# A change to a kernel

A Trainium2 kernel in Tile. Each change is traced through the code before it is run; then its result is given, and at the end why.

## The inputs

From the reference program:

~~~python
D_MODEL = 1024
BATCH = 1
SEQ = 256
DEPTH = 2
HEAD_DIM = 64
A_HEADS = 8
A_KV_HEADS = 2
B_GROUPS = ((128, 1), (512, 4), (2048, 16))
B_HEADS_PER_GROUP = 4
B_HEADS = len(B_GROUPS) * B_HEADS_PER_GROUP
GRID_W = 64
ROPE_THETA = 10000.0
Q_BLOCK = 128
N_EXPERTS = 16
N_GROUPS = 4
EXPERTS_PER_GROUP = N_EXPERTS // N_GROUPS
TOP_K = 2
D_EXPERT = 256
LN_EPS = 1e-5
RMS_EPS = 1e-6
DN_ALPHA = (2.0 * DEPTH) ** 0.25
DN_BETA = (8.0 * DEPTH) ** -0.25
A_Q = A_HEADS * HEAD_DIM
A_KV = A_KV_HEADS * HEAD_DIM
B_W = B_HEADS * HEAD_DIM
B_OUT = B_HEADS_PER_GROUP * HEAD_DIM
N_IN = A_Q + 2 * A_KV + 3 * B_W + 2 * D_MODEL
IN_SPLITS = (A_Q, A_Q + A_KV, A_Q + 2 * A_KV, A_Q + 2 * A_KV + B_W,
             A_Q + 2 * A_KV + 2 * B_W, A_Q + 2 * A_KV + 3 * B_W)
N_MEM = 256
N_BRANCH = 4
BRANCH_WIDTH = D_MODEL // N_BRANCH
IN_WIDTH = 9 * BRANCH_WIDTH
RET_HEADS = BRANCH_WIDTH // HEAD_DIM
RET_CHUNK = 128
POOL_WINDOWS = (2, 4, 8, 16)
POOL_GROUPS = len(POOL_WINDOWS)
def setup_inputs(seed=0):
    out = dict(first_inputs(seed))
    for name, value in second_inputs(seed + 1).items():
        if name != "x":
            out[name + "_2"] = value
    return out
def setup_inputs(seed=0):
    import zlib
    import numpy as np
    out = dict(_drawn_inputs(seed))
    spreads = {}
    factors = {'b_ada': 2.77,
     'q_norm_g': 8.0,
     'k_norm_g': 8.0,
     'norm_mem_g_2': 8.0,
     'ret_norm_g_2': 6.711,
     'pool_scale_2': 4.303,
     'na_q_norm_g_2': 8.0,
     'na_k_norm_g_2': 8.0,
     'na_rpb_2': 64.0,
     'mem_q_norm_g_2': 8.0,
     'mem_k_norm_g_2': 8.0,
     'norm_ffn_g_2': 2.978}
    for name, (base, spread) in spreads.items():
        noise = np.random.default_rng([zlib.crc32(name.encode()), seed]).standard_normal(out[name].shape)
        drawn = base * np.exp(spread * noise) if base else spread * noise
        out[name] = __import__('jax').numpy.asarray(drawn.astype(out[name].dtype))
    for name, factor in factors.items():
        out[name] = (out[name] * factor).astype(out[name].dtype)
    return out
~~~

## The kernel

This version passes the check below. Parts that the changes do not touch are left out, as marked.

~~~python
import math
from contextlib import ExitStack
import numpy as np
import concourse.bass as bass
import concourse.tile as tile
from concourse import mybir
F = mybir.dt.float32
R = mybir.dt.float32r
I32 = mybir.dt.int32
AF = mybir.ActivationFunctionType
OP = mybir.AluOpType
AX = mybir.AxisListType
DEPTH = 2
D = 1024
S = 256
NE = 16
FF = 2816
ALPHA = (2.0 * DEPTH) ** 0.25
LN_EPS = 1e-5
RMS_EPS = 1e-6
SLOPES = [2.0 ** (-8.0 * (h + 1) / 12) for h in range(12)]
TU = ((0, 2, 4, 6), ())
TJ = ((0, 1, 2, 3), ())
NB8, NRAW, NHL, NT2, NZ1 = 9, 4, 6, 6, 4
CV_C = 0
CV_BADA = 8
CV_PSC = CV_BADA + 96
CV_RET = CV_PSC + 4
CV_NAQ = CV_RET + 4
CV_NAK = CV_NAQ + 2
CV_MQ = CV_NAK + 2
CV_MK = CV_MQ + 2
CV_N = CV_MK + 2
class Block:
    def __init__(self, net, src, nk):
        self.net, self.r, self.nk = net, net.raw(src), nk
        self.parts = [None, None]
    def hi(self, i):
        net = self.net
        h = net.wh.tile([128, 1024], R, name="whi", tag="whi")
        net.nc.scalar.copy(h, self.r[:, i * 1024:(i + 1) * 1024])
        self.parts[i] = h
    def lo(self, i):
        net, h = self.net, self.parts[i]
        l = net.wl.tile([128, 1024], R, name="wlo", tag="wlo")
        net.nc.vector.tensor_sub(l, self.r[:, i * 1024:(i + 1) * 1024], h.bitcast(F))
        self.parts[i] = (h, l)
    def split(self, i):
        self.hi(i)
        self.lo(i)
    def __call__(self, k, cs):
        n = self.nk // 2
        nc_ = 2048 // self.nk
        h, l = self.parts[k // n]
        o = (k % n) * nc_
        sl = slice(o + cs.start, o + cs.stop)
        return h[:, sl], l[:, sl]
class Chain:
    def __init__(self, net, banks, lnr, xo, z, gain=None):
        self.net, self.nc, self.banks, self.lnr, self.xo, self.zo, self.gain = net, net.nc, banks, lnr, xo, z, gain
        self.sm = net.small([128, 4], "ln_sm", 4)
        self.u = net.sm.tile([128, D], F, name="y", tag="z1", bufs=NZ1)
    def y(self, x, g, alpha):
        nc, u = self.nc, self.u
        for h in range(2):
            hs = slice(h * 512, (h + 1) * 512)
            m = self.net.t2([128, 512], name="gm")
            nc.vector.tensor_mul(m, self.banks[h], g[:, hs])
            nc.vector.scalar_tensor_tensor(u[:, hs], x[:, hs], float(alpha), m, op0=OP.mult, op1=OP.add,
                                           accum_out=self.sm[:, h:h + 1])
        self.nmu = self.net.small([128, 1], "ln_nmu", 4)
        nc.vector.tensor_scalar(self.nmu, self.sm[:, 0:1], self.sm[:, 1:2], -1.0 / D, op0=OP.add, op1=OP.mult)
    def sq1(self):
        self.q = self.net.small([128, 1], "ln_q", 4)
        self.nc.scalar.activation(self.xo, self.u, AF.Square, bias=self.nmu, accum_out=self.q)
    def r1(self):
        self.rs = self.net.rstd(self.q, 1, LN_EPS, 1.0 / D)
    def s1(self):
        self.nc.vector.scalar_tensor_tensor(self.u, self.u, self.nmu, self.lnr[:, 0], op0=OP.add, op1=OP.mult)
    def stats(self):
        nc = self.nc
        st = self.net.small([128, 2, 6], "ln_st", 3)
        self.mv = self.net.small([128, 2], "ln_mv", 4)
        for h in range(2):
            nc.vector.bn_stats(st[:, h], self.banks[h])
        nc.vector.bn_aggr(self.mv, st)
        self.rs = self.net.rstd(self.mv[:, 1:2], 1, LN_EPS)
    def s1b(self):
        for h in range(2):
            hs = slice(h * 512, (h + 1) * 512)
            self.nc.vector.scalar_tensor_tensor(self.u[:, hs], self.banks[h], self.mv[:, 0:1], self.lnr[:, 0, hs],
                                                op0=OP.subtract, op1=OP.mult)
    def s2(self):
        self.nc.vector.scalar_tensor_tensor(self.xo, self.u, self.rs, self.lnr[:, 1], op0=OP.mult, op1=OP.add,
                                            accum_out=self.sm[:, 2:3])
    def sq2(self):
        nc = self.nc
        self.q = self.net.small([128, 1], "ln_q", 4)
        if self.gain is None:
            self.nmu = self.net.small([128, 1], "ln_nmu", 4)
            nc.vector.tensor_scalar_mul(self.nmu, self.sm[:, 2:3], -1.0 / D)
            nc.scalar.activation(self.zo, self.xo, AF.Square, bias=self.nmu, accum_out=self.q)
        else:
            nc.scalar.activation(self.zo, self.xo, AF.Square, accum_out=self.q)
    def r2(self):
        self.rs = self.net.rstd(self.q, 1, LN_EPS if self.gain is None else RMS_EPS, 1.0 / D)
    def z(self):
        if self.gain is None:
            self.nc.vector.tensor_scalar(self.zo, self.xo, self.nmu, self.rs, op0=OP.add, op1=OP.mult)
        else:
            self.nc.vector.scalar_tensor_tensor(self.zo, self.xo, self.rs, self.gain, op0=OP.mult, op1=OP.mult)
class Net:
    def __init__(self, tc, a, out, ctx, dbg=None):
# ... lines 114 to 116 left out
        P = lambda name, bufs, **k: ctx.enter_context(tc.tile_pool(name=name, bufs=bufs, **k))
        self.const = P("const", 1)
        self.big = P("big", NB8)
        self.wr = P("wr", NRAW)
        self.wh = P("wh", NHL)
        self.wl = P("wl", NHL)
        self.bg = []
        self.fills = []
        self.pend = None
        self.bg_on = True
        self.dr = P("dr", 1, space=bass.MemoryType.DRAM)
        self.mkv = {}
        self.sm = P("sm", 1)
        self.ps = P("ps", 1, space=bass.MemoryType.PSUM)
    def b8(self, shape, dt=F, name="b8"):
        return self.big.tile(shape, dt, name=name, tag="b8")
    def t2(self, shape, dt=F, name="t2"):
        return self.sm.tile(shape, dt, name=name, tag="t2", bufs=NT2)
    def small(self, shape, name, bufs=2, dt=F):
        return self.sm.tile(shape, dt, name=name, tag=name, bufs=bufs)
    def acc(self, name="acc"):
        return self.ps.tile([128, 512], F, name=name, tag="acc", bufs=4)
    def tp(self, name="tp"):
        return self.ps.tile([128, 512], F, name=name, tag="tp", bufs=2)
    def sb(self, name="sb"):
        return self.ps.tile([128, 512], F, name=name, tag="sb", bufs=2)
    def dbg(self, name, ap):
        if self.dbg_hook:
            self.dbg_hook(self, name, ap)
    def raw(self, src):
        r = self.wr.tile([128, 2048], F, name="wraw", tag="wraw")
        self.nc.sync.dma_start(r, src)
        return r
    def wblk(self, src, nk):
        b = Block(self, src, nk)
        b.split(0)
        b.split(1)
        self.tick()
        return b
    def tick(self):
        if self.bg and self.bg_on:
            self.bg.pop(0)()
    def fill(self, n=1):
        for _ in range(n):
            if self.fills:
                self.fills.pop(0)()
    @staticmethod
    def rows(w, k0, nk, c0, nc_):
        ld = w.shape[1]
        return bass.AP(tensor=w.tensor, offset=w.offset + k0 * 128 * ld + c0,
                       ap=[[ld, 128], [128 * ld, nk], [1, nc_]])
    def mm3(self, ps, l, r, first, last):
        mm = self.nc.tensor.matmul
        mm(ps, l[0], r[0], start=first, stop=False)
        mm(ps, l[0], r[1], start=False, stop=False)
        mm(ps, l[1], r[0], start=False, stop=last)
    def rstd(self, var, n, eps, scale=1.0):
        nc = self.nc
        v = self.small([128, 16], "rs_v", 3)
        r = self.small([128, 16], "rs_r", 4)
        nc.vector.tensor_scalar(v[:, :n], var, scale, eps, op0=OP.mult, op1=OP.add)
        nc.gpsimd.tensor_tensor(r[:, :n], v[:, :n], self.mhalf[:, :n], op=OP.pow)
        return r[:, :n]
    def ln_stats(self, x):
        nc = self.nc
        st = self.small([128, 2, 6], "ln_st", 3)
        mv = self.small([128, 2], "ln_mv", 4)
        for k in range(2):
            nc.vector.bn_stats(st[:, k], x[:, k * 512:(k + 1) * 512])
        nc.vector.bn_aggr(mv, st)
        return mv[:, 0:1], self.rstd(mv[:, 1:2], 1, LN_EPS)
    def head_rstd(self, x, nh):
        nc = self.nc
        sq = self.t2([128, 512], name="sq")
        ss = self.small([128, 16], "ssq", 3)
        nc.scalar.activation(sq[:, :nh * 64], x, AF.Square)
        nc.vector.tensor_reduce(ss[:, :nh], sq[:, :nh * 64].rearrange("p (h d) -> p h d", d=64),
                                axis=AX.X, op=OP.add)
        return self.rstd(ss[:, :nh], nh, RMS_EPS, 1.0 / 64)
    def fm_pair(self):
        return self.b8([128, 8, 256], R, name="fm_hi"), self.b8([128, 8, 256], R, name="fm_lo")
    def to_fm(self, z, t, fm, scale=None, shift=None):
        for b in range(2):
            self.fm_put(self.fm_tr(z, b), t, b, fm, scale, shift)
    def fm_tr(self, z, b, ps=None):
        p = ps or self.tp()
        for i in range(4):
            f = 4 * b + i
            self.nc.tensor.transpose(p[:, i * 128:(i + 1) * 128], z[:, f * 128:(f + 1) * 128], self.ident)
        return p
    def fm_put(self, p, t, b, fm, scale, shift):
        nc = self.nc
        hi, lo = fm
        ts = slice(t * 128, (t + 1) * 128)
        fs = slice(4 * b, 4 * b + 4)
        pv = p.rearrange("p (f w) -> p f w", f=4)
        if scale is not None:
            v = self.t2([128, 4, 128], name="fmv")
            for i in range(4):
                f = 4 * b + i
                if b:
                    nc.vector.tensor_scalar(v[:, i], pv[:, i], scale[:, f:f + 1], shift[:, f:f + 1],
                                            op0=OP.mult, op1=OP.add)
                else:
                    nc.scalar.activation(v[:, i], pv[:, i], AF.Identity,
                                         scale=scale[:, f:f + 1], bias=shift[:, f:f + 1])
            pv = v
        nc.scalar.copy(hi[:, fs, ts], pv)
        nc.vector.tensor_sub(lo[:, fs, ts], pv, hi[:, fs, ts].bitcast(F))
    def proj_tm(self, x, specs, nk=8, by_block=False):
        ws = []
        for srcs, ncol in specs:
            kb = 2048 // ncol
            ws.append([(self.wblk(src, kb) if isinstance(src, bass.AP) else src, n * kb, kb)
                       for n, src in enumerate(srcs)])
        banks = []
        for _, ncol in specs:
            b = self.acc()
            if ncol <= 256 and not by_block:
                banks.append([b[:, t * ncol:(t + 1) * ncol] for t in range(2)])
            else:
                banks.append([b[:, :ncol], self.acc()[:, :ncol]])
        def go(ps, t, ks, get, kb, ncol):
            ts = slice(t * 128, (t + 1) * 128)
            for f in ks:
                self.mm3(ps, (x[0][:, f, ts], x[1][:, f, ts]), get(f % kb, slice(0, ncol)), f == 0, f == nk - 1)
        if by_block:
            for half in range(2):
                for (srcs, ncol), w, bk in zip(specs, ws, banks):
                    for get, k0, kb in w:
                        ks = [k for k in range(k0, k0 + kb) if k // 4 == half]
                        for t in range(2):
                            go(bk[t], t, ks, get, kb, ncol)
            return banks
        for t in range(2):
            for (srcs, ncol), w, bk in zip(specs, ws, banks):
                for get, k0, kb in w:
                    go(bk[t], t, range(k0, k0 + kb), get, kb, ncol)
        return banks
    def fm_bank(self, x, get, col0, nk, nfeat=2):
        ps = self.acc()
        for i in range(nfeat):
            cs = slice(col0 + i * 128, col0 + (i + 1) * 128)
            for k in range(nk):
                self.mm3(ps[:, i * 256:(i + 1) * 256], get(k, cs), (x[0][:, k], x[1][:, k]),
                         k == 0, k == nk - 1)
        return ps
    def exps(self, s, zz, n=2, w=256, inplace=False):
        nc = self.nc
        nm = self.small([128, 4], "sm_nm", 4)
        nc.vector.tensor_reduce(nm[:, :n], s, axis=AX.X, op=OP.max, negate=True)
        p = s if inplace else self.t2([128, n, w], name="prob")
        for i in range(n):
            nc.scalar.activation(p[:, i], s[:, i], AF.Exp, bias=nm[:, i:i + 1], accum_out=zz[i])
        return p
    def heads_out(self, o, rz, nh, t, hi, lo):
        nc = self.nc
        n = self.t2([128, nh, 64], name="on")
        nc.vector.tensor_mul(n, o.rearrange("p (h d) -> p h d", d=64), rz[:, :, None].to_broadcast([128, nh, 64]))
        nf = n.rearrange("p h d -> p (h d)")
        p = self.tp()
        m = nh // 2
        for f in range(m):
            nc.tensor.transpose(p[:, f * 128:(f + 1) * 128], nf[:, f * 128:(f + 1) * 128], self.ident)
        ts = slice(t * 128, (t + 1) * 128)
        self.split_to(hi[:, :, ts], lo[:, :, ts], p[:, :m * 128].rearrange("p (f w) -> p f w", f=m))
    def split_to(self, hi, lo, ps, scale=None):
        nc = self.nc
        if scale is None:
            nc.scalar.copy(hi, ps)
            nc.vector.tensor_sub(lo, ps, hi.bitcast(F))
        else:
            nc.scalar.activation(hi, ps, AF.Copy, scale=scale)
            nc.vector.scalar_tensor_tensor(lo, ps, scale, hi.bitcast(F), op0=OP.mult, op1=OP.subtract)
    def setup(self):
        nc, a = self.nc, self.a
        C = lambda shape, name, dt=F: self.const.tile(shape, dt, name=name)
        self.cv = C([128, CV_N], "cv")
        self.ident = C([128, 128], "ident")
        self.x = self.b8([128, 2, D], name="x")
        nc.sync.dma_start(self.cv, a["cv"])
        nc.gpsimd.dma_start(self.ident, a["k_ident"])
        self.iota = C([128, 128], "iota")
# ... lines 300 to 302 left out
        nc.gpsimd.dma_start(self.gsel, a["k_gsel"])
        self.ones_r = C([128, 128], "ones", R)
        nc.vector.memset(self.ones_r.bitcast(F), 1.0)
        self.ones = self.ones_r.bitcast(F)
        self.mhalf = C([128, 16], "mhalf")
        nc.vector.memset(self.mhalf, -0.5)
        self.cond = C([128, 8], "cond")
        nc.scalar.activation(self.cond, self.cv[:, CV_C:CV_C + 8], AF.Silu)
        self.wrt = C([128, 8, NE], "wrt")
        nc.gpsimd.dma_start(self.wrt, self.rows(a["w_router"], 0, 8, 0, NE))
# ... lines 313 to 315 left out
    def ada_piece(self, l, pc, fin, row=False):
        nc = self.nc
        box = {}
        def load(k):
            if k == 0:
                box["acc"] = self.sm.tile([128, D], F, name="ada_acc", tag="s4b", bufs=2)
                if row:
                    nc.gpsimd.memset(box["acc"], 0.0)
                    nc.gpsimd.dma_start(box["acc"][0:1, :],
                                        bass.AP(tensor=self.a["b_ada"].tensor, offset=l * 6 * D + pc * D,
                                                ap=[[D, 1], [1, D]]))
            return self.raw(self.a["ada"][l, pc * 4 + k])
        def add(k, r):
            acc = box["acc"]
            for i in range(2):
                f = 2 * k + i
                rv = r[:, i * D:(i + 1) * D]
                if f == 0 and not row:
                    nc.vector.tensor_scalar_mul(acc, rv, self.cond[:, 0:1])
                else:
                    nc.vector.scalar_tensor_tensor(acc, rv, self.cond[:, f:f + 1], acc, op0=OP.mult, op1=OP.add)
            if k == 3:
                fin(acc)
        def go(k):
            r = load(k)
            self.settle()
            self.pend = lambda: add(k, r)
        return [lambda k=k: go(k) for k in range(4)]
    def settle(self):
        if self.pend:
            self.pend()
            self.pend = None
    def ada_cols(self, l, acc, dst, f0, n, off, j, plus):
        nc = self.nc
        ps = self.sb()
        for f in range(n):
            nc.tensor.matmul(ps[:, f:f + 1], acc[:, off + f * 128:off + (f + 1) * 128],
                             self.ones[:, 0:1], start=True, stop=True)
        bc = CV_BADA + 48 * l + 8 * j + f0
        nc.vector.scalar_tensor_tensor(dst[:, f0:f0 + n], ps[:, :n], float(plus), self.cv[:, bc:bc + n],
                                       op0=OP.add, op1=OP.add)
    def ada_row(self, acc, scale):
        nc = self.nc
        row = self.small([128, D], "grow", 2)
        for h in range(2):
            ps = self.tp()
            nc.tensor.matmul(ps, self.ones, acc[:, h * 512:(h + 1) * 512], start=True, stop=True)
            nc.scalar.activation(row[:, h * 512:(h + 1) * 512], ps, AF.Copy, scale=float(scale))
        return row
    def ada_mod1(self, l):
        self.mod1 = (self.small([128, 8], "sh1", 2), self.small([128, 8], "sc1", 2))
        sh, sc = self.mod1
        def fin(b, acc):
            self.ada_cols(l, acc, sh, 4 * b, 4, 0, 0, 0)
            self.ada_cols(l, acc, sc, 4 * b, 4, 512, 1, 1)
        return [self.ada_piece(l, b, lambda acc, b=b: fin(b, acc)) for b in range(2)]
    def bcast_row(self, dst, src, off, n):
        self.nc.gpsimd.dma_start(dst, bass.AP(tensor=src.tensor, offset=src.offset + off, ap=[[0, 128], [1, n]]))
    def flush(self, left=0):
        self.bg_on = True
        while len(self.bg) > left:
            self.tick()
        if not self.bg:
            self.settle()
    def block1(self, l):
        nc, a = self.nc, self.a
# ... lines 382 to 385 left out
        sh2, sc2 = self.small([128, 8], "sh2", 2), self.small([128, 8], "sc2", 2)
        nxt = self.ada_mod1(l + 1) if l + 1 < DEPTH else []
        self.bg += self.ada_piece(l, 3, lambda acc: self.ada_cols(l, acc, sh2, 0, 8, 0, 3, 0))
        self.bg += self.ada_piece(l, 4, lambda acc: self.ada_cols(l, acc, sc2, 0, 8, 0, 4, 1))
        self.bg += self.ada_piece(l, 2, lambda acc: m2.update(g1=self.ada_row(acc, 0.5)), True)
        self.bg += self.ada_piece(l, 5, lambda acc: m2.update(g2=self.ada_row(acc, 1.0)), True)
        for st in nxt:
            self.bg += st
        self.mixer(l, self.hT)
        mT = self.mem_fm(l)
        lnr = self.b8([128, 2, D], name="lnrow")
        self.bcast_row(lnr[:, 0], a["ln1_g"][l], 0, D)
        self.bcast_row(lnr[:, 1], a["ln1_b"][l], 0, D)
        banks = self.tm_out(self.mrg, a["wo"][l], 8)
        self.flush(7 if nxt else 0)
        self.settle()
        g1, g2 = m2["g1"], m2["g2"]
        z2 = self.b8([128, 2, D], name="z2")
        self.router_mod(sc2, sh2)
        mem = [Block(self, a["wmkv"][l, i], 4) for i in range(2)]
        gu = [Block(self, a["moe"][l, i], 4) for i in range(2)]
        with self.tc.manual_schedule(engines={mybir.EngineType.DVE, mybir.EngineType.Activation}):
            c = [Chain(self, banks[t], lnr, self.z1(t, name="xm"), z2[:, t]) for t in range(2)]
            xm = [ch.xo for ch in c]
            c0, c1 = c
# ... lines 411 to 413 left out
            c0.r1()
            mem[0].hi(0)
            mem[0].hi(1)
            c0.s2()
            c0.sq2()
            mem[0].lo(0)
            c0.r2()
            mem[0].lo(1)
            c0.z()
            mem[1].hi(0)
            c1.y(x[:, 1], g1, ALPHA)
            zT = self.b8([128, 8, 256], name="zT")
# ... lines 426 to 428 left out
            c1.r1()
            mem[1].lo(0)
            mem[1].hi(1)
            c1.s2()
            c1.sq2()
            mem[1].lo(1)
            c1.r2()
            c1.z()
            self.moe_route(z2, zT, mem, mT, gu, l)
        xb = self.b8([128, 2, D], name="xb")
        for t in range(2):
            nc.scalar.activation(xb[:, t], xm[t], AF.Copy, scale=float(ALPHA))
        self.bg_on = False
        self.moe(l, z2, sc2, sh2, xb, g2, gu)
        self.hT = self.hT2
        self.dbg(f"xf{l}", self.x)
    def after(self, l, banks):
        nc, a = self.nc, self.a
        self.x = self.b8([128, 2, D], name="x")
        nxt = l + 1 < DEPTH
        gain = None if nxt else self.gain_row("norm_mix_g_2", 0)
        sh1, sc1 = self.mod1 if nxt else (None, None)
        pre, lnr = self.pre, self.lnr2
        hT = self.hT2 = self.fm_pair()
        c = [Chain(self, banks[t], lnr, self.x[:, t], self.z1(t, name="z"), gain) for t in range(2)]
        c0, c1 = c
        c0.stats()
        c0.s1b()
        c0.s2()
        c0.sq2()
        c1.stats()
        c0.r2()
        c0.z()
        c1.s1b()
        pre[1].split(0)
        self.fm_put(self.fm_tr(c0.zo, 0), 0, 0, hT, sc1, sh1)
        pre[1].split(1)
        self.fm_put(self.fm_tr(c0.zo, 1), 0, 1, hT, sc1, sh1)
        c1.s2()
        c1.sq2()
        pre[2].split(0)
        c1.r2()
        c1.z()
        pre[2].split(1)
        for b in range(2):
            self.fm_put(self.fm_tr(c1.zo, b), 1, b, hT, sc1, sh1)
    def first(self):
        nc, a, x = self.nc, self.a, self.x
        p0, p1 = self.ada_mod1(0)
        sh1, sc1 = self.mod1
        self.hT = self.fm_pair()
        for k, st in enumerate(p0):
            st()
            if k < 2:
                nc.sync.dma_start(x[:, k], a["x"][0, k * 128:(k + 1) * 128])
        zs = []
        for t in range(2):
            z = self.z1(t, name="z")
            mu, rs = self.ln_stats(x[:, t])
            nc.vector.tensor_scalar(z, x[:, t], mu, rs, op0=OP.subtract, op1=OP.mult)
            zs.append(z)
        w = a["win"][0]
        for b in range(2):
            ps = [self.fm_tr(zs[t], b) for t in range(2)]
            if b:
                for st in p1:
                    st()
            self.settle()
            for t in range(2):
                self.fm_put(ps[t], t, b, self.hT, sc1, sh1)
            if b == 0:
                w0, w2 = self.wblk(w[0], 4), self.wblk(w[2], 8)
        w1 = self.wblk(w[1], 4)
        self.rope_tables(0)
        v = self.t2([128, 128], name="tril_in")
        nc.gpsimd.dma_start(v, a["k_tril"])
        nc.gpsimd.tensor_copy(self.tril, v)
        self.qkv = self.proj_tm(self.hT, [([w0, w1], 512), ([w2], 256)], by_block=True)
    def z1(self, t, name):
        return self.sm.tile([128, D], F, name=name, tag="z1", bufs=NZ1)
    def tm_out(self, x, srcs, nk):
        banks = [[self.acc() for _ in range(2)] for _ in range(2)]
        nb = nk // 2
        def go(t, b, get):
            ts = slice(t * 128, (t + 1) * 128)
            for k in range(2):
                f = 2 * b + k
                for h in range(2):
                    self.mm3(banks[t][h], (x[0](f)[:, ts], x[1](f)[:, ts]),
                             get(k, slice(h * 512, (h + 1) * 512)), f == 0, f == nk - 1)
        last = []
        for b in range(nb):
            get = self.wblk(srcs[b], 2)
            if b < nb - 3:
                go(0, b, get)
                go(1, b, get)
            else:
                last.append((b, get))
        for t in range(2):
            for b, get in last:
                go(t, b, get)
        return banks
    def rope_tables(self, l):
        nc, a = self.nc, self.a
        gq = self.small([128, 2, 64], "gqk", 1)
        self.bcast_row(gq[:, 0], a["q_norm_g"][l], 0, 64)
        self.bcast_row(gq[:, 1], a["k_norm_g"][l], 0, 64)
        rope = self.t2([128, 2, 2, 64], name="rope")
        nc.gpsimd.dma_start(rope, a["k_rope"])
        rt = self.sm.tile([128, 2, 2, 2, 64], F, name="ropeg", tag="grow", bufs=2)
        for i in range(2):
            for t in range(2):
                nc.gpsimd.tensor_mul(rt[:, i, t, 0], rope[:, t, 0], gq[:, i])
                gv = gq[:, i].rearrange("p (d e) -> p d e", e=2)
                sv = rope[:, t, 1].rearrange("p (d e) -> p d e", e=2)
                ov = rt[:, i, t, 1].rearrange("p (d e) -> p d e", e=2)
                for e in range(2):
                    nc.gpsimd.tensor_mul(ov[:, :, e], sv[:, :, e], gv[:, :, 1 - e])
        self.rt = rt
    def mixer(self, l, hT):
        nc, a = self.nc, self.a
        w = a["win"][l]
        rt = self.rt
        self.bg_on = False
        if l == 0:
            qa, kva = self.qkv
        else:
            qa, kva = self.proj_tm(hT, [([self.pre[0], self.pre[1]], 512), ([self.pre[2]], 256)])
        u1, u2, u3 = [self.b8([128, 2048], name="dil") for _ in range(3)]
        qdT = u1[:, 0:1536].rearrange("p (c w) -> p c w", c=6)
# ... lines 559 to 566 left out
        gt = [self.b8([128, 8, 256], name="gate") for _ in range(2)]
        def fm_job(i, dst, func, scale):
            hl = self.wblk(w[i], 8)
            ps = self.fm_bank(hT, hl, 0, 8)
            nc.scalar.activation(dst, ps, func, scale=scale)
        def vd_job(dst, n, srcs):
            bk, = self.proj_tm(hT, [(srcs, n)])
            for t in range(2):
                nc.scalar.copy(dst[:, t], bk[t])
        for dst, i0, sc in ((qdT, 3, 0.125), (kdT, 6, 1.0)):
            for b in range(3):
# ... lines 578 to 582 left out
        qaT = self.sm.tile([128, 4, 256], F, name="qaT", tag="grow", bufs=2)
        kaT = self.sm.tile([128, 256], F, name="kaT", tag="kaT", bufs=1)
        qrs = []
        krs = []
        for t in range(2):
            nc.scalar.copy(va[:, t], kva[t][:, 128:256])
            for which, src, nh in ((0, qa[t][:, :512], 8), (1, kva[t][:, :128], 2)):
                rs = self.head_rstd(src, nh)
                if which == 0:
                    v = self.small([128, 16], "rs8", 2)
                    nc.vector.tensor_scalar_mul(v[:, :nh], rs, 0.125)
                    rs = v[:, :nh]
                A = self.t2([128, nh, 64], name="ropeA")
                B = self.t2([128, nh, 32, 2], name="ropeB")
                s3 = src.rearrange("p (h d) -> p h d", d=64)
                s4 = src.rearrange("p (h d e) -> p h d e", d=32, e=2)
                cc = rt[:, which, t, 0][:, None, :].to_broadcast([128, nh, 64])
                nc.vector.tensor_mul(A, s3, cc)
                sv = rt[:, which, t, 1].rearrange("p (d e) -> p d e", e=2)
                for e in range(2):
                    nc.vector.tensor_mul(B[:, :, :, e], s4[:, :, :, 1 - e],
                                         sv[:, None, :, e].to_broadcast([128, nh, 32]))
                nc.vector.tensor_add(A, A, B.rearrange("p h d e -> p h (d e)"))
                o = self.t2([128, 512], name="roped")
                rb = rs[:, :, None].to_broadcast([128, nh, 64])
                if which == 0:
                    for s in range(2):
                        ov = o.rearrange("p (j s d) -> p j s d", j=4, s=2)[:, :, s]
                        nc.vector.tensor_mul(ov, A[:, s * 4:(s + 1) * 4],
                                             rs[:, s * 4:(s + 1) * 4, None].to_broadcast([128, 4, 64]))
                    qrs.append(o)
                else:
                    nc.vector.tensor_mul(o[:, :128].rearrange("p (h d) -> p h d", d=64), A, rb)
                    krs.append(o)
        for jj in range(2):
            p = self.tp()
            for i in range(2):
                for t in range(2):
# ... lines 621 to 623 left out
            nc.scalar.copy(qaT[:, 2 * jj:2 * jj + 2], p)
        p = self.tp()
        for t in range(2):
            nc.tensor.transpose(p[:, t * 128:(t + 1) * 128], krs[t][:, :128], self.ident)
# ... lines 628 to 631 left out
        def scores(j):
            pr = []
            for h in range(2):
                s = self.sb()
                hs = slice(h * 64, (h + 1) * 64)
                for t in range(2):
                    nc.tensor.matmul(s[:, t * 256:(t + 1) * 256], qaT[hs, j, t * 128:(t + 1) * 128], kaT[hs, :],
                                     start=True, stop=True)
                n = 2 * j + h
                pr.append(self.exps(s.rearrange("p (n w) -> p n w", n=2), [zz[:, t, n:n + 1] for t in range(2)]))
            return pr
        def values(j, pr):
            for h in range(2):
                p = self.tp()
                for t in range(2):
                    for c in range(2):
# ... lines 648 to 652 left out
                for t in range(2):
                    for c in range(2):
                        nc.tensor.matmul(ob[t][:, n * 64:(n + 1) * 64], pt[:, c, t * 128:(t + 1) * 128],
                                         va[:, c, h * 64:(h + 1) * 64], start=(c == 0), stop=(c == 1))
        self.bg_on = True
        for j in range(4):
            pr = scores(j)
# ... lines 660 to 671 left out
        ob = self.sm.tile([128, 2, 2, 256], R, name="ob", tag="s4b", bufs=2)
        zz = self.small([128, 2, 8], "att_z", 2)
        od = [self.acc("obacc") for _ in range(2)]
        for j in range(4):
            hs = slice(j % 2 * 64, (j % 2 + 1) * 64)
            for t in range(2):
                sb = self.sm.tile([128, 3, 256], F, name="sbias", tag="z1", bufs=NZ1)
                s = self.sb()
                for g in range(3):
                    if g == 2:
                        s = self.sb()
                    sv = s[:, (g % 2) * 256:(g % 2 + 1) * 256]
                    ch = 2 * g + j // 2
                    nc.tensor.matmul(sv, qdT[hs, ch, t * 128:(t + 1) * 128], kdT[hs, ch, :], start=True, stop=True)
                    nc.vector.scalar_tensor_tensor(sb[:, g], dist[t][g], -SLOPES[4 * g + j], sv,
                                                   op0=OP.mult, op1=OP.add)
                self.exps(sb.rearrange("p g w -> p (g w)")[:, None, :], [zz[:, t, j:j + 1]], 1, 768, True)
                if (2 * j + t) in TU[l]:
                    self.tick()
                self.fill()
                pt = self.sm.tile([128, 3, 256], F, name="ptd", tag="z1", bufs=NZ1)
                for g0, n in ((0, 2), (2, 1)):
                    p = self.tp()
                    for g in range(g0, g0 + n):
                        for c in range(2):
                            nc.tensor.transpose(p[:, (2 * (g - g0) + c) * 128:(2 * (g - g0) + c + 1) * 128],
                                                sb[:, g, c * 128:(c + 1) * 128], self.ident)
                    nc.scalar.copy(pt[:, g0:g0 + n], p[:, :n * 256].rearrange("p (g w) -> p g w", g=n))
                for g in range(3):
                    h = 4 * g + j
                    for c in range(2):
                        v = vd0[:, c, h * 64:(h + 1) * 64] if h < 8 else vd1[:, c, (h - 8) * 64:(h - 7) * 64]
                        nc.tensor.matmul(od[t][:, j * 64:(j + 1) * 64], pt[:, g, c * 128:(c + 1) * 128], v,
                                         start=(g == 0 and c == 0), stop=(g == 2 and c == 1))
# ... lines 706 to 710 left out
        for b in range(2):
            hl = self.wblk(a["wa"][l, b], 4)
            for i in range(2):
                ps = self.fm_bank((oa[:, 0], oa[:, 1]), hl, i * 256, 4)
                fs = slice(4 * b + 2 * i, 4 * b + 2 * i + 2)
                nc.vector.scalar_tensor_tensor(mr[:, fs], gt[0][:, fs], 1.0, ps.rearrange("p (f w) -> p f w", f=2),
                                               op0=OP.add, op1=OP.mult)
        mh = self.b8([128, 8, 256], R, name="mrg_hi")
        ml = self.b8([128, 8, 256], R, name="mrg_lo")
        hl = self.wblk(a["wb"][l, 0], 2)
        for b in range(4):
            ps = self.fm_bank((ob[:, 0], ob[:, 1]), hl, b * 256, 2)
            fs = slice(2 * b, 2 * b + 2)
            m = self.t2([128, 2, 256], name="m2")
            nc.vector.scalar_tensor_tensor(m, gt[1][:, fs], 1.0, ps.rearrange("p (f w) -> p f w", f=2),
                                           op0=OP.add, op1=OP.mult)
            nc.vector.tensor_add(m, m, mr[:, fs])
            nc.scalar.copy(mh[:, fs], m)
            nc.vector.tensor_sub(ml[:, fs], m, mh[:, fs].bitcast(F))
        self.mrg = ((lambda f: mh[:, f]), (lambda f: ml[:, f]))
    def router_mod(self, sc2, sh2):
        nc = self.nc
        wr = self.wr2 = self.small([128, 8, NE], "wr2", 1)
        for f in range(8):
            nc.gpsimd.tensor_scalar_mul(wr[:, f], self.wrt[:, f], sc2[:, f:f + 1])
        ps = self.tp()
        for f in range(8):
            nc.tensor.matmul(ps[:, :NE], sh2[:, f:f + 1].to_broadcast([128, 128]), self.wrt[:, f],
                             start=(f == 0), stop=(f == 7))
        self.br = self.small([128, NE], "br", 1)
        nc.vector.tensor_copy(self.br, ps[:, :NE])
    def router_in(self, z, zT, t):
        for b in range(2):
            p = self.fm_tr(z[:, t], b)
            self.nc.scalar.copy(zT[:, 4 * b:4 * b + 4, t * 128:(t + 1) * 128], p.rearrange("p (f w) -> p f w", f=4))
    def moe_route(self, z, zT, mem_w, mT, gu, l):
# ... lines 747 to 753 left out
        nc.vector.tensor_sub(self.zl[:, 0], z[:, 0], self.zh[:, 0].bitcast(F))
        ps = self.sb()
        for t in range(2):
            for f in range(8):
# ... lines 758 to 761 left out
        nc.vector.tensor_tensor(lg, ps[:, :2 * NE].rearrange("p (t e) -> p t e", t=2),
                                self.br[:, None, :].to_broadcast([128, 2, NE]), op=OP.add)
        sg = self.small([128, 2, NE], "sg", 1)
        nc.scalar.activation(sg, lg, AF.Sigmoid)
# ... lines 766 to 768 left out
        nc.vector.tensor_tensor(sel.rearrange("p (t g) e -> p t (g e)", t=2), sg,
                                self.rbias[:, None, :].to_broadcast([128, 2, NE]), op=OP.add)
        s6 = self.small([128, 8, 6], "s6", 1)
        o = 0
# ... lines 773 to 782 left out
        nc.vector.tensor_reduce(gm, gs, axis=AX.X, op=OP.max)
# ... lines 784 to 786 left out
        nc.vector.tensor_reduce(gm, eq, axis=AX.X, op=OP.min)
        nc.vector.tensor_tensor(mem, eq, gm[:, :, None].to_broadcast([128, 2, 4]), op=OP.is_equal)
        ps = self.sb()
# ... lines 790 to 811 left out
        nc.vector.tensor_reduce(rk, gtt, axis=AX.X, op=OP.add)
# ... lines 813 to 828 left out
    def gate_up(self, l, e, hx, pre=None):
        ps = self.tp("gu")
        for i in range(2):
            get = pre[i] if pre else self.wblk(self.a["moe"][l, 3 * e + i], 4)
            for k in range(4):
                f = 4 * i + k
                self.mm3(ps, (hx[0](f), hx[1](f)), get(k, slice(0, 512)), f == 0, f == 7)
        return ps
    def act(self, ps, cws):
        nc = self.nc
        si = self.t2([128, 256], name="si")
        nc.scalar.activation(si, ps[:, 0:256], AF.Silu)
        nc.vector.scalar_tensor_tensor(si, si, cws, ps[:, 256:512], op0=OP.mult, op1=OP.mult)
        p = self.tp()
        for c in range(2):
            nc.tensor.transpose(p[:, c * 128:(c + 1) * 128], si[:, c * 128:(c + 1) * 128], self.ident)
        at = self.t2([128, 2, 2, 128], R, name="at")
        self.split_to(at[:, 0], at[:, 1], p[:, :256].rearrange("p (c s) -> p c s", c=2))
        return at
    def down(self, l, e, at, y):
        get = self.wblk(self.a["moe"][l, 3 * e + 2], 2)
        for c in range(2):
            for hf in range(2):
                self.mm3(y[hf], (at[:, 0, c], at[:, 1, c]), get(c, slice(hf * 512, (hf + 1) * 512)),
                         e % 4 == 0 and c == 0, e % 4 == 3 and c == 1)
# ... lines 854 to 901 left out
        def scatter(g):
            for t in range(2):
                for hf in range(2):
                    hs = slice(hf * 512, (hf + 1) * 512)
                    if g == 3:
                        nc.tensor.matmul(banks[t][hf], self.ident, xb[:, t, hs], start=False, stop=False)
                    for i in range(2):
                        nc.tensor.matmul(banks[t][hf], dT[g // 2][:, g % 2, t * 128:(t + 1) * 128],
                                         ys[g][:, i, hs], start=(g == 0 and i == 0), stop=(g == 3 and i == 1))
        at = None
# ... lines 912 to 941 left out
        with self.tc.manual_schedule(engines={mybir.EngineType.DVE, mybir.EngineType.Activation}):
# ... lines 943 to 947 left out
    def moe_y(self, y, g2):
        yy = self.b8([128, 2, 1024], R, name="yy")
        vs = []
        for hf in range(2):
            hs = slice(hf * 512, (hf + 1) * 512)
            v = self.t2([128, 512], name="yg")
            self.nc.vector.tensor_mul(v, y[hf], g2[:, hs])
            vs.append(v)
        for hf in range(2):
            hs = slice(hf * 512, (hf + 1) * 512)
            self.split_to(yy[:, 0, hs], yy[:, 1, hs], vs[hf])
        return yy
# ... lines 960 to 1015 left out
    def gain_row(self, name, l):
        row = self.small([128, D], "grow", 2)
        self.bcast_row(row, self.a[name][l], 0, D)
        return row
    def rms_fm(self, x, t, grow, fm):
        nc = self.nc
        z = self.z1(t, name="zr")
        ss = self.small([128, 1], "rms_ss", 3)
        nc.scalar.activation(z, x, AF.Square, accum_out=ss)
        rs = self.rstd(ss, 1, RMS_EPS, 1.0 / D)
        nc.vector.scalar_tensor_tensor(z, x, rs, grow, op0=OP.mult, op1=OP.mult)
        self.to_fm(z, t, fm)
    def mem_fm(self, l):
        nc, a = self.nc, self.a
        grow = self.z1(0, name="mem_g")
        self.bcast_row(grow, a["norm_mem_g_2"][l], 0, D)
        mT = self.fm_pair()
        for t in range(2):
            m = self.z1(t, name="mem")
            nc.gpsimd.dma_start(m, a["mem_2"][0, t * 128:(t + 1) * 128])
            self.rms_fm(m, t, grow, mT)
        return mT
    def mem_mm(self, ws, mT):
        bk, = self.proj_tm(mT, [(ws, 512)])
        return bk
    def mem_kv(self, l, bk):
        nc, a = self.nc, self.a
        mkv = self.sm.tile([128, 2, 2, 256], F, name="mkv", tag="s4b", bufs=2)
# ... lines 1044 to 1056 left out
        self.mkv[l] = self.dr.tile([128, 2, 2, 256], F, name=f"mkv{l}", tag=f"mkv{l}")
# ... lines 1058 to 1089 left out
    def heads_fm(self, srcs, nh, outs):
# ... lines 1091 to 1098 left out
        for i, (dst, gain) in enumerate(outs):
# ... lines 1100 to 1104 left out
            nc.scalar.activation(dst, p.rearrange("p (c w) -> p c w", c=2), AF.Copy, scale=gain)
    def full_attn(self, qT, kT, v, voff, bias, oh, ol):
        nc = self.nc
        zz = self.small([128, 2, 8], "att_z", 2)
# ... lines 1109 to 1143 left out
    def block2(self, l):
# ... lines 1145 to 1154 left out
        mkv = self.sm.tile([128, 2, 2, 256], F, name="mkv", tag="s4b", bufs=2)
# ... lines 1156 to 1160 left out
        st = {}
        def gate_job(n, b):
            if b == 0:
                st["gt"] = self.b8([128, 8, 256], name="gate")
            hl = self.wblk(a["wg2"][l, 4 * n + b], 8)
            ps = self.fm_bank(hT, hl, 0, 8)
            nc.scalar.activation(st["gt"][:, 2 * b:2 * b + 2], ps, AF.Tanh, scale=0.5)
# ... lines 1168 to 1192 left out
        bk, banks = self.proj_tm(hT, [([p[0], p[1]], 512), ([p[2], w[3]], 512)])
# ... lines 1194 to 1202 left out
        for t in range(2):
            v = bk[t].rearrange("p (h d) -> p h d", d=64)
            A = self.t2([128, 8, 64], name="rotA")
            B = self.t2([128, 8, 64], name="rotB")
# ... lines 1207 to 1283 left out
        for hp in range(2):
            b = self.sm.tile([128, 2, 2, 256], F, name="nab", tag="z1", bufs=NZ1)
# ... lines 1286 to 1289 left out
        bk, bk2 = self.proj_tm(hT, [([w[5], w[6]], 512), ([w[7], w[8]], 512)])
# ... lines 1291 to 1296 left out
        mqT = self.sm.tile([128, 2, 256], F, name="mqT", tag="grow", bufs=2)
# ... lines 1298 to 1311 left out
        hT = self.fm_pair()
# ... lines 1313 to 1359 left out
    def run(self, stop=99):
        nc = self.nc
        self.ctx.enter_context(self.tc.manual_schedule(engines={mybir.EngineType.Pool, mybir.EngineType.SP}))
        self.setup()
        self.gq8 = self.const.tile([128, 4], F, name="gq8")
        nc.vector.tensor_scalar_mul(self.gq8[:, 0:2], self.cv[:, CV_NAQ:CV_NAQ + 2], 0.125)
        nc.vector.tensor_scalar_mul(self.gq8[:, 2:4], self.cv[:, CV_MQ:CV_MQ + 2], 0.125)
        self.rgain = self.const.tile([128, 4], F, name="rgain")
# ... lines 1368 to 1374 left out
def _constants():
# ... lines 1376 to 1400 left out
        lo, hi = np.clip(p - h, 0, S), np.clip(p + h, 0, S)
# ... lines 1402 to 1411 left out
    return {
        "k_ident": np.eye(128, dtype=f), "k_iota": np.tile((k - 4096).astype(f), (128, 1)),
# ... lines 1414 to 1416 left out
def _lay_out(inp):
    c = lambda v: np.ascontiguousarray(v).reshape(-1, 128).T
    two = lambda v: np.concatenate([v, v]).reshape(-1, 128).T
    cols = [c(inp["c"]), c(inp["b_ada"])]
# ... lines 1421 to 1429 left out
    for k in ("x", "b_ada", "q_norm_g", "k_norm_g", "ln1_g", "ln1_b", "w_router", "router_bias", "ln2_g", "ln2_b",
              "mem_2", "norm_mix_g_2", "norm_mem_g_2", "norm_ffn_g_2", "ret_decay_fwd_2", "ret_decay_bwd_2",
              "pool_w_2"):
        arr[k] = np.ascontiguousarray(inp[k])
    def blocks(w, cols, nk):
        out = []
        for cs in cols:
            v = np.concatenate([w[:, a:b] for a, b in cs], 1)
            v = v.reshape(-1, nk, 128, v.shape[1]).transpose(0, 2, 1, 3)
            out += list(v.reshape(v.shape[0], 128, -1))
        return out
    def each(n, step, c0=0):
        return [[(c0 + i * step, c0 + (i + 1) * step)] for i in range(n)]
    st = {k: [] for k in ("ada", "win", "wa", "wb", "wo", "moe", "win2", "wg2", "wbr2", "wo2", "ffi", "ffo", "wmkv")}
# ... lines 1444 to 1473 left out
def kernel(**inputs):
    import concourse.bacc as bacc
    from concourse.bass_utils import run_bass_kernel_spmd
    arrays = _lay_out({k: np.asarray(v) for k, v in inputs.items()})
    nc = bacc.Bacc("TRN2", target_bir_lowering=False, num_devices=1)
    aps = {k: nc.dram_tensor("in_" + k, v.shape, mybir.dt.from_np(v.dtype), kind="ExternalInput").ap()
           for k, v in arrays.items()}
    out = nc.dram_tensor("out", (1, S, D), F, kind="ExternalOutput").ap()
    with tile.TileContext(nc) as tc, ExitStack() as ctx:
        Net(tc, aps, out, ctx).run()
    r = run_bass_kernel_spmd(nc, [{"in_" + k: v for k, v in arrays.items()}], core_ids=[0])
    return r.results[0]["out"]
~~~

## The check

Each version is built for the chip and then run in the instruction-level simulator with its race detector on. The run must end, and the outputs must be finite and agree with the reference within bounds. A version can fail by a data race, a semaphore race, a deadlock, NaN or inf, wrong values, a read of memory that it has not written, or a refusal by the build. The simulator fills memory that was never written with NaN and refuses most reads of bytes that still belong to an earlier tile. Tile gives a tile its slot at its first write; tiles of one tag take their slots in the order in which the code first writes them, while other ready work may be reordered; a deadlock over slots is found when the kernel is built.

## Change 1, to the kernel above

~~~diff
--- before.py
+++ after.py
@@ -21,6 +21,7 @@
 SLOPES = [2.0 ** (-8.0 * (h + 1) / 12) for h in range(12)]
 TU = ((0, 2, 4, 6), ())
 TJ = ((0, 1, 2, 3), ())
+FD, FW = (8, 6), (6, 0)
 NB8, NRAW, NHL, NT2, NZ1 = 9, 4, 6, 6, 4
 CV_C = 0
 CV_BADA = 8
@@ -474,36 +475,123 @@
             self.fm_put(self.fm_tr(c1.zo, b), 1, b, hT, sc1, sh1)
     def first(self):
         nc, a, x = self.nc, self.a, self.x
-        p0, p1 = self.ada_mod1(0)
-        sh1, sc1 = self.mod1
-        self.hT = self.fm_pair()
-        for k, st in enumerate(p0):
-            st()
-            if k < 2:
-                nc.sync.dma_start(x[:, k], a["x"][0, k * 128:(k + 1) * 128])
-        zs = []
-        for t in range(2):
-            z = self.z1(t, name="z")
-            mu, rs = self.ln_stats(x[:, t])
-            nc.vector.tensor_scalar(z, x[:, t], mu, rs, op0=OP.subtract, op1=OP.mult)
-            zs.append(z)
         w = a["win"][0]
-        for b in range(2):
-            ps = [self.fm_tr(zs[t], b) for t in range(2)]
-            if b:
-                for st in p1:
-                    st()
-            self.settle()
+        E = mybir.EngineType
+        with self.tc.manual_schedule(engines={E.DVE, E.Activation, E.PE}):
+            md = self.small([128, 2, 8], "md", 1)
+            bias = self.small([128, 2, 8], "bada0", 1)
+            nc.vector.tensor_copy(bias[:, 0], self.cv[:, CV_BADA:CV_BADA + 8])
+            nc.vector.tensor_scalar_add(bias[:, 1], self.cv[:, CV_BADA + 8:CV_BADA + 16], 1.0)
+            hT = self.hT = self.fm_pair()
             for t in range(2):
-                self.fm_put(ps[t], t, b, self.hT, sc1, sh1)
-            if b == 0:
-                w0, w2 = self.wblk(w[0], 4), self.wblk(w[2], 8)
-        w1 = self.wblk(w[1], 4)
+                nc.sync.dma_start(x[:, t], a["x"][0, t * 128:(t + 1) * 128])
+            raws = [[], []]
+            def load(b):
+                for k in range(4):
+                    r = self.wr.tile([128, 2048], F, name="wraw", tag="wraw")
+                    for i in range(2):
+                        nc.sync.dma_start(r[:, i * D:(i + 1) * D], a["ada"][0, b * 4 + k][:, i * D:(i + 1) * D])
+                        raws[b].append(r[:, i * D:(i + 1) * D])
+            def add(b, acc, f):
+                if f == 0:
+                    nc.vector.tensor_scalar_mul(acc, raws[b][0], self.cond[:, 0:1])
+                else:
+                    nc.vector.scalar_tensor_tensor(acc, raws[b][f], self.cond[:, f:f + 1], acc, op0=OP.mult, op1=OP.add)
+            def cols(ps, n, v, s):
+                for c in range(8):
+                    nc.tensor.matmul(ps[:, n * 8 + c:n * 8 + c + 1], v[:, c * 128:(c + 1) * 128], s, start=True, stop=True)
+            def mod(b, ps, n):
+                v = ps[:, :8]
+                if n > 1:
+                    v = self.small([128, 8], "adah", 2)
+                    nc.vector.tensor_reduce(v, ps[:, :8 * n].rearrange("p (k c) -> p c k", c=8), axis=AX.X, op=OP.add)
+                nc.vector.tensor_tensor(md[:, :, 4 * b:4 * b + 4], v.rearrange("p (j c) -> p j c", j=2),
+                                        bias[:, :, 4 * b:4 * b + 4], op=OP.add)
+            def put_hi(p, t, b):
+                pv = p.rearrange("p (f w) -> p f w", f=4)
+                for i in range(4):
+                    f = 4 * b + i
+                    nc.scalar.activation(hT[0][:, f, t * 128:(t + 1) * 128], pv[:, i], AF.Identity,
+                                         scale=md[:, 1, f:f + 1], bias=md[:, 0, f:f + 1])
+            def put_lo(p, t, b):
+                pv = p.rearrange("p (f w) -> p f w", f=4)
+                v = self.t2([128, 4, 128], name="fmv")
+                for i in range(4):
+                    f = 4 * b + i
+                    nc.vector.tensor_scalar(v[:, i], pv[:, i], md[:, 1, f:f + 1], md[:, 0, f:f + 1],
+                                            op0=OP.mult, op1=OP.add)
+                fs, ts = slice(4 * b, 4 * b + 4), slice(t * 128, (t + 1) * 128)
+                nc.vector.tensor_sub(hT[1][:, fs, ts], v, hT[0][:, fs, ts].bitcast(F))
+            def warm(n):
+                ps = self.tp("warm")
+                for _ in range(n):
+                    nc.tensor.matmul(ps, self.ones, self.ones[:, None, :].to_broadcast([128, 4, 128]),
+                                     start=True, stop=True)
+            zs = []
+            st = [self.ln_stats(x[:, t]) for t in range(2)]
+            for t in range(2):
+                z = self.z1(t, name="z")
+                nc.vector.tensor_scalar(z, x[:, t], st[t][0], st[t][1], op0=OP.subtract, op1=OP.mult)
+                zs.append(z)
+            load(0)
+            acc = [self.sm.tile([128, D], F, name="ada_acc", tag="s4b", bufs=2) for _ in range(2)]
+            tr = [self.fm_tr(zs[t], 0, self.acc()) for t in range(2)]
+            warm(FW[0])
+            for f in range(FD[0]):
+                add(0, acc[0], f)
+            ps = self.sb()
+            cols(ps, 0, acc[0], self.ones[:, 0:1])
+            for i, f in enumerate(range(FD[0], 8)):
+                cols(ps, 1 + i, raws[0][f], self.cond[:, f:f + 1])
+            mod(0, ps, 9 - FD[0])
+            w0, w2 = Block(self, w[0], 4), Block(self, w[2], 8)
+            put_hi(tr[0], 0, 0)
+            put_lo(tr[0], 0, 0)
+            w0.hi(0)
+            w0.lo(0)
+            w0.hi(1)
+            put_hi(tr[1], 1, 0)
+            w0.lo(1)
+            put_lo(tr[1], 1, 0)
+            w2.split(0)
+            w2.split(1)
+            load(1)
+            qa = [self.acc() for _ in range(2)]
+            kva = [self.sb() for _ in range(2)]
+            def go(bk, ncol, t, ks, get, kb):
+                for f in ks:
+                    ts = slice(t * 128, (t + 1) * 128)
+                    self.mm3(bk[t][:, :ncol], (hT[0][:, f, ts], hT[1][:, f, ts]), get(f % kb, slice(0, ncol)),
+                             f == 0, f == 7)
+            for t in range(2):
+                go(qa, 512, t, range(4), w0, 4)
+            for t in range(2):
+                go(kva, 256, t, range(4), w2, 8)
+            tr = [self.fm_tr(zs[t], 1) for t in range(2)]
+            for f in range(FD[1]):
+                add(1, acc[1], f)
+            ps = self.sb()
+            for i, f in enumerate(range(FD[1], 8)):
+                cols(ps, 1 + i, raws[1][f], self.cond[:, f:f + 1])
+            cols(ps, 0, acc[1], self.ones[:, 0:1])
+            warm(FW[1])
+            mod(1, ps, 9 - FD[1])
+            w1 = Block(self, w[1], 4)
+            put_hi(tr[0], 0, 1)
+            put_lo(tr[0], 0, 1)
+            put_hi(tr[1], 1, 1)
+            put_lo(tr[1], 1, 1)
+            w1.split(0)
+            w1.split(1)
+            for t in range(2):
+                go(kva, 256, t, range(4, 8), w2, 8)
+            for t in range(2):
+                go(qa, 512, t, range(4, 8), w1, 4)
+        self.qkv = [[b[:, :512] for b in qa], [b[:, :256] for b in kva]]
         self.rope_tables(0)
         v = self.t2([128, 128], name="tril_in")
         nc.gpsimd.dma_start(v, a["k_tril"])
         nc.gpsimd.tensor_copy(self.tril, v)
-        self.qkv = self.proj_tm(self.hT, [([w0, w1], 512), ([w2], 256)], by_block=True)
     def z1(self, t, name):
         return self.sm.tile([128, D], F, name=name, tag="z1", bufs=NZ1)
     def tm_out(self, x, srcs, nk):
~~~

### Trace

1. Hunks, in order.
- Constants: `FD, FW = (8, 6), (6, 0)` is new.
- `first`, opening: the `ada_mod1(0)` pieces and `settle` calls go. A `manual_schedule` over DVE, Activation and PE opens. `md` and `bias` are new small tiles, [128, 2, 8], one buffer each.
- `load`, `add`, `cols`, `mod`: raw tiles of tag `wraw` (4 slots), `ada_acc` in tag `s4b` (2 slots), and PSUM columns of tag `sb`.
- `put_hi`, `put_lo`, `warm`: `hT` halves, tag `t2`, and PSUM tag `tp`.
- Body: transposes into `self.acc()`, then `qa` in `acc`, `kva` in `sb`, second transposes in `tp`, a second `self.sb()`.
- End: `self.qkv` becomes slices of `qa` and `kva`; the by-block `proj_tm` call goes.

2. Who writes the modulation? `bias[:, 0]` takes `cv` 8..15, the shift columns for j = 0; `bias[:, 1]` takes 16..23 plus 1.0, the scale columns. For b = 0, `cols(ps, 0, acc[0], ...)` writes columns 0..7 for c = 0..7. The old `fin` used offset 0 for shift and 512 for scale, four columns each, which is j = c // 4. `v.rearrange("p (j c) -> p j c", j=2)` gives the same split, and `md[:, :, 4*b:4*b+4]` receives it. The values match the old ones.

3. b = 1: FD[1] = 6, so f = 6 and 7 go to `cols(ps, 1, ...)` and `cols(ps, 2, ...)`, writing columns 8..15 and 16..23, and `acc[1]` fills 0..7. Each matmul has start=True. Does that destroy earlier columns? The Trainium skill's PSUM page says a first matmul clears bits and not data over the bank, and no column here accumulates later. `mod` with n = 3 reads `ps[:, :24]` and reduces over k. The VectorE output `adah` is in SBUF. The arithmetic is sound.

4. `wraw`, 4 slots. `load(0)` takes four tiles. `Block(self, w[0], 4)` and w2 take the fifth and sixth, waiting for the first two ada tiles, which `add(0, acc[0], f)` for f = 0..3 finishes with earlier on DVE. `load(1)` takes four more, behind ada tiles 2 and 3 and the raws of w0 and w2; all splits of w0 and w2 come before the adds of b = 1. w1 waits for the first b = 1 tile, read by f = 0 and 1. No cycle in this tag.

5. `whi` and `wlo`, 6 slots each: w0, w2 and w1 take two apiece, six in total. `s4b` takes `acc[0]` and `acc[1]`, two of two. `z1` takes two of four. These fit.

6. PSUM tag `acc`, 4 slots: `tr = [self.fm_tr(zs[t], 0, self.acc()) ...]` takes two, and `qa` takes two more, which `go(qa, 512, t, range(4), w0, 4)` first writes. Four of four, so there is no wait. Tag `tp`, 2 slots: `warm(6)` takes one and has no reader, so it is released after its last matmul; the second pair of transposes takes two. `warm(0)` calls `self.tp("warm")` and writes nothing, so no slot is asked for by a write.

7. PSUM tag `sb`, 2 slots (`tag="sb", bufs=2`). First writes in code order:
- S0: `ps = self.sb()` for b = 0, written by `cols(ps, 0, acc[0], ...)`, last read by `mod(0, ps, 1)`. It occupies slot 0 and is then released.
- S1: `kva[0]`, first written by `go(kva, 256, 0, range(4), w2, 8)`.
- S2: `kva[1]`, first written by the same call with t = 1.
- S3: `ps = self.sb()` for b = 1, first written by `cols(ps, 1, raws[1][6], self.cond[:, 6:7])`.
S1 and S2 fill both slots. Does either get released before S3 must be written?

8. The accessors of `kva[0]`: matmuls for f = 0..3, then `go(kva, 256, t, range(4, 8), w2, 8)` near the end of the block, then `self.qkv` hands it to the mixer, where `nc.scalar.copy(va[:, t], kva[t][:, 128:256])`, `head_rstd` and the `nc.vector.tensor_mul` calls on `s3` and `s4` read it. `kva[1]` has the same life. Neither has its last access before the f = 4..7 matmuls.

9. Can those f = 4..7 matmuls run without S3? They read `hT[0][:, f, ts]` and `hT[1][:, f, ts]` for f = 4..7. Those bytes are written by `put_hi(tr[0], 0, 1)` and its siblings, which take `md[:, 1, f:f+1]` for f = 4..7. That part of `md` is written only by `mod(1, ps, 9 - FD[1])`, which reads S3. So S3's first write waits for a release of `kva[0]` or `kva[1]`, and that release waits for matmuls that depend on data computed from S3. The cycle closes through data.

10. Could reordering avoid it? PE is under `manual_schedule`, so its order is the written one: the S3 columns precede the last kva matmuls. Tiles of one tag are also first written in code order, so S3 cannot take its slot ahead of S1 and S2. Even without the PE order, the release needs the mixer's reads, which come after all eight f values. Could b = 0's slot be a third one? No: S0, S1, S2 and S3 share two slots, and only S0 is freed. The banks total 4 + 2 + 2 = 8, so there is no spare bank either.

11. Remaining places, briefly. `hT` columns f = 0..3 are written by `put_hi` and `put_lo` with b = 0 before their matmuls. `get(f % kb, ...)` gives 0..3 for w0, 0..7 for w2 and 0..3 for w1 at f = 4..7, which matches the source blocks. Accumulation groups of `qa[t]` and `kva[t]` each have a bank of their own with start only at f = 0, so nothing clears their bits. `warm` has a moving operand of 512 columns, one bank. `self.cond`, `self.ones` and `self.ident` come from `setup`, whose printed lines write them. `x` is written by the two DMAs before `ln_stats`. Part of `setup` and `run` is left out, but nothing above leans on it.

12. Weighing: the one fault found is the slot cycle of steps 7 to 10. It rests on printed lines and holds on every schedule: three live `sb` tiles over two slots, with the third needed to finish the first two. It is met while the kernel is being built, before any value could be checked. The forecast is a deadlock over slots.

Verdict before the run: it deadlocks (chance of passing: 3 in 100).

### Result

The version deadlocked.

~~~text
DeadlockException: Deadlock detected!
Tile dec_p_13349 (needed by I-13356, InstMemset from kernel.py::1162) is waiting for a slot of tag 'dec_p' (without tag= or offset=, a tile's tag is its name) of pool 'sm' (bufs=1); all of that tag's slots are held by dec_p_9326.
Tile sb_306 (needed by I-307, InstMatmult from kernel.py::502) is waiting for a slot of tag 'sb' (without tag= or offset=, a tile's tag is its name) of pool 'ps' (bufs=2); all of that tag's slots are held by sb_240, sb_241.
Tile wraw_678 (needed by I-679, InstDMACopy from kernel.py::149) is waiting for a slot of tag 'wraw' (without tag= or offset=, a tile's tag is its name) of pool 'wr' (bufs=4); all of that tag's slots are held by wraw_235, wraw_335, wraw_446, wraw_506.
If the tiles on a line above must be live at the same time, raise bufs= for their tag or give some of them another tag.
  line 1570, in kernel: with tile.TileContext(nc) as tc, ExitStack() as ctx:
~~~

## Trying a fix

Steps 7 to 10 found it: `sb_306`, the b = 1 `ps`, waits while `sb_240` and `sb_241`, the two `kva` banks, hold both slots of `sb`. The line at fault is `kva = [self.sb() for _ in range(2)]`. The repair moves these banks to `acc`, where `tr` frees two slots.

~~~diff
--- before.py
+++ after.py
@@ -558,5 +558,5 @@
             load(1)
             qa = [self.acc() for _ in range(2)]
-            kva = [self.sb() for _ in range(2)]
+            kva = [self.acc() for _ in range(2)]
             def go(bk, ncol, t, ks, get, kb):
                 for f in ks:
~~~

`acc` then has six first writes over four slots: two `tr`, two `qa`, two `kva`. The `tr` banks end at `put_lo(tr[1], 1, 0)`, written before any `kva` matmul, so no cycle forms. `sb` keeps only the two `ps` tiles. The mixer again meets four held `acc` banks, as in the passing kernel. The `wraw` line should follow from the same blockage; the `dec_p` line rests on left-out code, so a hidden second fault is the remaining risk. Chance of passing: 88 in 100.

The patched version passed the check.

The patch cures the fault: the build and the checked run both pass, though not run on a chip. The `wraw` and `dec_p` waits went too, with nothing else changed, so neither was a separate fault. The split of the accumulation stays. The wait of `kva` for the `tr` banks is already implied, since the `qa` matmuls written before those of `kva` need both `put_lo` results of b = 0. The patch gives up two `acc` banks that the mixer would have had free, and leaves the two `sb` banks to it instead.

## Why change 1 failed

The rule is Tile's: a tile gets its slot at its first write, a tag lends only `bufs` slots, and a slot returns only after its tile's last access.

Before the change, `proj_tm` took the K/V accumulators from `self.acc()`, and its matmuls were written after both modulation halves. In `first`, no open accumulator shared tag `sb` with the short-lived modulation columns.

On a chip. The build stops while the instructions are being ordered, so no program exists and nothing reaches a chip.

The trace in hindsight. The forecast was right, and steps 7 to 10 decided it. The message confirms the tag, its holders and the waiting matmul. The recounts hold for the failing version: `acc` has 2 + 2 tiles in `first`, `whi` and `wlo` six each, the banks are 4 + 2 + 2 = 8, and FD[1] = 6 gives columns 8..15 and 16..23. The message's `dec_p` line was not foreseen; the patched version, which moves only `kva`, shows that it followed from the `sb` cycle. The patched version also supports the value and indexing checks of steps 2, 3 and 11, which its one line leaves alone.

To carry over. When a computation is split so that accumulators stay open across a later stage, count the live tiles of their PSUM tag against `bufs` and ask whether finishing the open ones needs a new tile of that same tag.
